# A change to a kernel

A Trainium2 kernel in Tile. Each change is traced through the code before it is run; then its result is given, and at the end why.

## The inputs

From the reference program:

~~~python
D_MODEL = 1024
BATCH = 1
SEQ = 256
DEPTH = 2
HEAD_DIM = 64
GDN_WIDTH = 3 * D_MODEL // 8
CONV_WIDTH = D_MODEL // 4
FOX_WIDTH = D_MODEL - GDN_WIDTH - CONV_WIDTH
MIX_WIDTH = GDN_WIDTH + CONV_WIDTH + FOX_WIDTH
GDN_HEADS = GDN_WIDTH // HEAD_DIM
FOX_HEADS = FOX_WIDTH // HEAD_DIM
GDN_SHORT_CONV = 4
GDN_CHUNK = 64
CONV_KERNEL = 31
FOX_BLOCK = 128
FFN_DENSE = ((8 * D_MODEL // 3 + 127) // 128) * 128
N_EXPERTS = 8
TOP_K = 2
FFN_EXPERT = 7 * D_MODEL // 2
MOE_BLOCK = 128
N_DENSE = (DEPTH + 1) // 2
N_MOE = DEPTH // 2
DEEPNORM_ALPHA = (2 * DEPTH) ** 0.25
DEEPNORM_BETA = (8 * DEPTH) ** -0.25
LN_EPS = 1e-5
NORM_EPS = 1e-6
IN_SIZES = (GDN_WIDTH, GDN_WIDTH, GDN_WIDTH, GDN_HEADS, GDN_HEADS, GDN_WIDTH,
            2 * CONV_WIDTH,
            FOX_WIDTH, FOX_WIDTH, FOX_WIDTH, FOX_HEADS)
IN_COLS = sum(IN_SIZES)
GRID_W = 64
CTX_LEN = 256
N_MIXERS = 4
Q_BLOCK = 128
ROPE_BASE = 10000.0
EPS = 1e-6
NEG_INF = -1e30
GQA_HEADS = 16
GQA_KV_HEADS = 4
def setup_inputs(seed=0):
    out = dict(first_inputs(seed))
    for name, value in second_inputs(seed + 1).items():
        if name != "x":
            out[name + "_2"] = value
    return out
def setup_inputs(seed=0):
    import zlib
    import numpy as np
    out = dict(_drawn_inputs(seed))
    spreads = {}
    factors = {'mix_scale': 3.266,
     'gdn_norm_w': 4.116,
     'cnv_dw_b': 5.077,
     'cnv_ln_g': 4.997,
     'cnv_ln_b': 8.0,
     'norm1_g_2': 8.0,
     'norm2_g_2': 6.481,
     'ffn_conv_b_2': 7.099,
     'gqa_q_norm_g_2': 8.0,
     'gqa_k_norm_g_2': 8.0,
     'mla_q_norm_g_2': 8.0,
     'mla_kv_norm_g_2': 8.0,
     'final_norm_g_2': 2.787}
    for name, (base, spread) in spreads.items():
        noise = np.random.default_rng([zlib.crc32(name.encode()), seed]).standard_normal(out[name].shape)
        drawn = base * np.exp(spread * noise) if base else spread * noise
        out[name] = jnp.asarray(drawn.astype(out[name].dtype))
    for name, factor in factors.items():
        out[name] = (out[name] * factor).astype(out[name].dtype)
    return out
~~~

## The kernel

This version passes the check below. Parts that the changes do not touch are left out, as marked.

~~~python
from itertools import chain
from contextlib import ExitStack
import numpy as np
import concourse.bass as bass
import concourse.tile as tile
from concourse import mybir
F32 = mybir.dt.float32
R = mybir.dt.float32r
U32 = mybir.dt.uint32
AF = mybir.ActivationFunctionType
OP = mybir.AluOpType
AX = mybir.AxisListType
PSUM = bass.MemoryType.PSUM
D = 1024
T = 256
# ... lines 16 to 33 left out
BESIDE_GQA = (0, 1)
# ... lines 35 to 46 left out
def rope_tables(rot):
    t = np.arange(T)
    row = (t // 64).astype(np.float32)
    col = (t % 64).astype(np.float32)
# ... lines 51 to 59 left out
        self.at = {}
# ... lines 61 to 67 left out
        self.at[name] = (self.n, a.shape[1])
# ... lines 69 to 75 left out
    same = (i[:, None] // 64) == (i[None, :] // 64)
# ... lines 77 to 117 left out
def pack(inp):
# ... lines 119 to 140 left out
    pv.add("cc", columns(g["c_ctx_2"]))
# ... lines 142 to 151 left out
    for l in range(2):
        for n, src in (("dtb", "gdn_dt_bias"), ("fb", "fox_f_bias"), ("alog", "gdn_a_log"), ("nw", "gdn_norm_w")):
# ... lines 154 to 156 left out
            rows.parts.append(v)
    for n, v in (("gq", g["gqa_q_norm_g_2"][0]), ("gk", g["gqa_k_norm_g_2"][0])):
        for m, v in ((n, v), (n + "s", v[GSWAP])):
            rows.at[m] = (rows.n, 64)
            rows.n += 64
            rows.parts.append(v.reshape(1, -1))
# ... lines 163 to 172 left out
    A["ctx"] = g["ctx_2"].reshape(T, D)
    A["final_g"] = g["final_norm_g_2"].reshape(1, D)
# ... lines 175 to 190 left out
class Net:
    def __init__(self, tc, A, cat, pat, rat, es):
# ... lines 193 to 197 left out
        self.raw = pool("raw", RB)
# ... lines 199 to 202 left out
        self.tp = pool("tp", 2, space=PSUM)
        self.C = self.V = self.Rw = self.M = None
        self.ident = self.cp.tile([128, 128], F32, name="ident")
        nc.sync.dma_start(self.ident, A["ident"])
# ... lines 207 to 228 left out
    def load_masks(self):
        if self.M is None:
            n = self.A["masks"].shape[1]
            self.M = self.mp.tile([128, n], mybir.dt.uint8, name="M")
            raw = self.raw.tile([128, 1024], F32, tag="raw", name="raw")
            self.nc.sync.dma_start(raw[:, :n], self.A["masks"])
            self.nc.vector.tensor_copy(self.M, raw[:, :n])
# ... lines 236 to 248 left out
    def tbank(self, name="tp"):
        return self.tp.tile([128, 512], F32, tag="tp", name=name)
    def small(self, n, tag, bufs=None):
        return self.sp.tile([128, n], F32, tag=tag, name=tag, bufs=bufs)
    def raw_tile(self):
        self.turn += 1
        pool = self.more if self.more is not None and self.turn * MORE % (RB + MORE) < MORE else self.raw
        return pool.tile([128, 1024], F32, tag="raw", name="raw")
    def unit(self, src, n, parts=1):
        nc = self.nc
        raw = self.raw_tile()
        nc.sync.dma_start(raw.rearrange("p (a b) -> p a b", a=parts) if parts > 1 else raw[:, :n], src)
        return self.unit_split(raw, n)
    def unit_split(self, raw, n):
        nc = self.nc
        hi = self.wp.tile([128, 1024], R, tag="hi", name="hi")
        nc.scalar.activation(hi[:, :n], raw[:, :n], AF.Copy)
        lo = self.wp.tile([128, 1024], R, tag="lo", name="lo")
        nc.vector.tensor_tensor(lo[:, :n], raw[:, :n], hi[:, :n].bitcast(F32), OP.subtract)
        return hi, lo
    def split(self, hi, lo, src):
        self.nc.scalar.activation(hi, src, AF.Copy)
# ... lines 271 to 282 left out
    def row(self, src, pool=None, tag="raw"):
        t = (pool or self.raw).tile([128, 1024], F32, tag=tag, name="row")
        self.nc.sync.dma_start(t, src.partition_broadcast(128))
        return t
    def ln_rows(self, kind, l, pool=None, tags=("raw", "raw")):
        return [self.row(self.A[f"ln_{kind}_{n}"][l:l + 1, :], pool, tag) for n, tag in zip("gb", tags)]
# ... lines 289 to 316 left out
    def down(self, lhs, src, fin):
        for _ in self.down_steps(lhs, src, range(lhs[0].shape[1]), fin):
            pass
    def mixer(self, l, x, xT):
        nc, tc = self.nc, self.tc
        mm = nc.tensor.matmul
        with ExitStack() as es:
# ... lines 324 to 326 left out
            ident = self.ident
            h64 = lambda ap: ap.rearrange("p (h d) -> p h d", d=64)
            s64 = lambda ap: ap[:, :, None].to_broadcast([128, ap.shape[1], 64])
# ... lines 330 to 341 left out
            nat = one([128, 2, 402], "nat")
# ... lines 343 to 361 left out
            i12 = ident[:, None, :].to_broadcast([128, 12, 128])
# ... lines 363 to 372 left out
            def proj(jb):
# ... lines 374 to 378 left out
                if jb < 9:
                    a = t256()
                    nc.scalar.activation(a, ps, AF.Copy, scale=cwh[:, 4 * jb + 3:4 * jb + 4])
# ... lines 382 to 387 left out
                elif jb < 15:
                    for ro in range(2):
                        h = 2 * ((jb - 9) % 3) + ro
                        src = ps[64 * ro:64 * ro + 64, :]
                        for half in range(2 if jb >= 12 else 1):
                            rr = slice(64 * half, 64 * half + 64)
                            nc.scalar.activation((kh if jb >= 12 else qs)[rr, h, :], src, AF.Copy)
# ... lines 395 to 398 left out
                elif jb < 17:
                    nc.scalar.activation(cv[:, jb - 15, :], ps, AF.Copy)
# ... lines 401 to 404 left out
            def proj_natural(n, wsrc, dst):
# ... lines 406 to 414 left out
                for t in range(2):
                    nc.scalar.activation(dst[:, t, :], acc[t][:, :n], AF.Copy)
            def decays_log():
                S = one([128, 2, 12], "S")
                bc2 = lambda ap: ap[:, None, :].to_broadcast([128, 2, ap.shape[1]])
                nc.vector.tensor_tensor(S[:, :, 0:6], nat[:, :, 0:6], bc2(self.r(f"dtb{l}")), OP.add)
                nc.vector.tensor_tensor(S[:, :, 6:12], nat[:, :, 12:18], bc2(self.r(f"fb{l}")), OP.add)
# ... lines 422 to 443 left out
                nc.scalar.activation(beta, nat[:, :, 6:12], AF.Tanh, scale=0.5)
                nc.vector.tensor_scalar(beta, beta, 0.5, 0.5, OP.mult, OP.add)
                nc.vector.tensor_scalar(nbeta, beta, -1.0, None, OP.mult)
            def output_gate(bb):
                gt = nat[:, bb, NGATE:NGATE + 384]
# ... lines 449 to 451 left out
                nc.vector.tensor_tensor(h64(gt), h64(gt), hnw[:, None, :].to_broadcast([128, 6, 64]), OP.mult)
            def running_sums():
                b = self.tbank()
# ... lines 455 to 464 left out
            def decays(q):
                rb = self.bank()
                for j in range(4):
                    u = 4 * q + j
                    bb, h = divmod(u, 6)
                    mm(rb[:, j * 128:j * 128 + 128], G[:, bb, h:h + 1].to_broadcast([128, 128]), self.c("trib"),
# ... lines 471 to 493 left out
            def transpose_norms():
                ssT = self.tbank()
                for bb in range(2):
                    nc.tensor.transpose(ssT[:12, bb * 128:bb * 128 + 128], invn[:, 12 * bb:12 * bb + 12], ident)
                nc.scalar.activation(inv, ssT[:12, :T], AF.Copy)
            def normalise(jb):
                bcst = self.tbank()
                mm(bcst[:, :T], self.c("selb", 12)[:, jb * 128:jb * 128 + 128], inv, start=True, stop=True)
                nc.vector.tensor_tensor(qkv[:, jb, :], qkv[:, jb, :], bcst[:, :T], OP.mult)
            def natural_kv(bb, kv):
                b = self.tbank()
                for p in range(3):
                    nc.tensor.transpose(b[:, p * 128:p * 128 + 128],
                                        qkv[:, 3 + 3 * kv + p, bb * 128:bb * 128 + 128], ident)
# ... lines 508 to 513 left out
            def grown(p):
                b = self.tbank()
                for bb in range(2):
                    for ro in range(2):
                        mm(b[64 * ro:64 * ro + 64, bb * 128:bb * 128 + 128],
                           G[:, bb, 2 * p + ro:2 * p + ro + 1].to_broadcast([128, 64]), self.c("trib"), start=True, stop=True)
# ... lines 520 to 541 left out
            def fox_front(h):
                cb = self.tbank("cb")
                gf = [G[:, kb, 6 + h:7 + h].to_broadcast([128, 128]) for kb in range(2)]
# ... lines 545 to 565 left out
            def fox_turn(h):
                lg = fox.pop(h)
                pt = self.tbank()
                for o in range(0, 384, 128):
                    nc.tensor.transpose(pt[:, o:o + 128], lg[:, o:o + 128], ident)
                pts = p2.tile([128, 384], F32, tag="pts", name="pts")
                nc.scalar.activation(pts, pt[:, :384], AF.Copy)
# ... lines 573 to 591 left out
            def level_mask(n, lv, w):
                return half(self.M[:, None, n * 128:n * 128 + 128], lv, w).to_broadcast([128, 4, 64 >> lv, 1 << lv])
            def half_bank(lv):
                return self.bank()[:, :256].rearrange("p (n b m) -> p n b m", n=4, m=2 ** lv)
            def level_first(lv, q):
# ... lines 597 to 602 left out
                else:
# ... lines 604 to 606 left out
                    nc.scalar.activation(Y[:, sl, :].rearrange("p n (b m) -> p n b m", m=2 ** lv), bv, AF.Copy)
            def turned(src, q):
                b = self.bank().rearrange("p (n s) -> p n s", n=4)
                for j in range(4):
                    nc.tensor.transpose(b[:, j, :], src[:, 4 * q + j, :], ident)
                return b
            def level_turn(q):
                nc.scalar.activation(Dn[:, 4 * q:4 * q + 4, :], turned(Dp, q), AF.Copy)
# ... lines 615 to 630 left out
            def put(blk, src, sc):
                nc.scalar.activation(mh[:, blk, :], src, AF.Copy, scale=sc)
                nc.vector.scalar_tensor_tensor(ml[:, blk, :], src, sc, mh[:, blk, :].bitcast(F32), OP.mult, OP.subtract)
            def put_transposed(p, blk, src):
                b = self.tbank()
                for bb in range(2):
                    nc.tensor.transpose(b[:, bb * 128:bb * 128 + 128], src[:, bb, p * 128:p * 128 + 128], ident)
                put(blk, b[:, :T], mix()[:, blk:blk + 1])
            def conv_norm():
                cn = ub
                for bb in range(2):
                    b = self.tbank()
                    for j in range(2):
                        nc.tensor.transpose(b[:, j * 128:j * 128 + 128], cv[:, j, bb * 128:bb * 128 + 128], ident)
# ... lines 645 to 652 left out
            def conv_out(j):
                b = self.tbank()
                for bb in range(2):
                    nc.tensor.transpose(b[:, bb * 128:bb * 128 + 128], ub[:, bb, j * 128:j * 128 + 128], ident)
# ... lines 657 to 667 left out
            steps = {
                "gates": lambda: proj_natural(402, f"wing{l}", nat), "foxv": lambda: proj_natural(384, f"winv{l}", fv),
# ... lines 670 to 693 left out
            for bb in range(2):
# ... lines 695 to 703 left out
                nc.scalar.activation(wT[:, :, bb * 128:bb * 128 + 128], b[:, :384].rearrange("p (a s) -> p a s", a=3), AF.Copy)
# ... lines 705 to 708 left out
            def beside(n):
# ... lines 710 to 715 left out
            def output_norm(bb):
# ... lines 717 to 723 left out
                nc.vector.tensor_tensor(o, o, nat[:, bb, NGATE:NGATE + 384], OP.mult)
                nc.vector.tensor_tensor(h64(o), h64(o), s64(rs), OP.mult)
            for c in range(4):
# ... lines 727 to 729 left out
                if c > 0:
                    ws = self.tbank()
# ... lines 732 to 734 left out
                    beside(1)
                if c < 3:
                    up = self.tbank()
# ... lines 738 to 747 left out
                if c < 3:
                    for hf in range(2):
                        rr = slice(64 * hf, 64 * hf + 64)
                        sv = St[rr, :, rr]
                        if c > 0:
                            nc.vector.tensor_tensor(sv, sv, eg[rr, :, 64 * c + 63:64 * c + 64].to_broadcast([64, 3, 64]), OP.mult)
# ... lines 754 to 756 left out
                nc.scalar.activation(osb[rows, bb, :], ob[rows, :384], AF.Copy)
                beside(1)
# ... lines 759 to 762 left out
            beside(2)
            run(LAST[4])
            beside(3)
# ... lines 766 to 777 left out
    def ffn(self, x, xT):
# ... lines 779 to 781 left out
        with ExitStack() as es:
# ... lines 783 to 788 left out
            def down(fb, hi, lo):
# ... lines 790 to 794 left out
            for fb in range(FB):
# ... lines 796 to 808 left out
                pend.append((fb, hi, lo))
                if len(pend) > 1:
                    down(*pend.pop(0))
                self.fill(4)
            self.drain()
            down(*pend.pop(0))
# ... lines 815 to 819 left out
    def moe_unit(self, base, u, plain=False):
# ... lines 821 to 823 left out
        raw = self.raw_tile()
        self.nc.sync.dma_start(raw, src)
        return raw,
    def dense_expert(self, p, base, gate, xT, ysum):
        nc = self.nc
        xh, xl = xT
        for g in range(7):
# ... lines 831 to 848 left out
            for t in range(2):
                tb = self.tbank()
                for f in range(4):
                    nc.tensor.transpose(tb[:, f * 128:f * 128 + 128], sa[:, t, f * 128:f * 128 + 128], self.ident)
# ... lines 853 to 869 left out
    def moe(self, x, keep):
        nc, tc = self.nc, self.tc
        mm = nc.tensor.matmul
        ident = self.ident
        right = lambda es, name, bufs=1: es.enter_context(tc.tile_pool(name=name, bufs=bufs, side="right"))
        with ExitStack() as es, ExitStack() as er, ExitStack() as ex:
# ... lines 876 to 889 left out
            nc.scalar.activation(lt, lb, AF.Copy)
            lb = self.tbank()
            for t in range(2):
                nc.tensor.transpose(lb[:, 8 * t:8 * t + 8], lt[:, t * 128:t * 128 + 128], ident[:8, :8])
# ... lines 894 to 930 left out
            wide = lambda ap: ap.to_broadcast([128, 2, 8])
# ... lines 932 to 947 left out
            ysum = pb.tile([128, 2, D], F32, name="ysum")
            nc.scalar.activation(ysum, x, AF.Copy, scale=ALPHA)
# ... lines 950 to 964 left out
            def pair_turn(p, sa):
                tb = self.tbank()
                for f in range(4):
                    nc.tensor.transpose(tb[:, f * 128:f * 128 + 128], sa[:, f * 128:f * 128 + 128], ident)
# ... lines 969 to 972 left out
            def stack_turn(p, sa, tanh, tag):
                tb = self.tbank()
# ... lines 975 to 982 left out
                if tanh:
# ... lines 984 to 986 left out
                    nc.scalar.activation(hi, hf, AF.Copy, scale=0.5)
# ... lines 988 to 993 left out
            def scatter(y, n):
                pt = p.tile([128, T], R, tag="pt", name="pt", bufs=1)
                nc.scalar.activation(pt, PT[:, n, :], AF.Copy)
                for h in range(2):
# ... lines 998 to 1001 left out
                    for t in range(2):
                        b = self.tbank()
# ... lines 1004 to 1008 left out
            def first_expert():
                ya = [dp.tile([128, D], F32, name=f"ya{i}") for i in range(2)]
                for g in range(7):
                    sp, ss = dp.tile([128, 512], F32, tag="esp", name="esp"), dp.tile([128, 2, 512], F32, tag="ess", name="ess")
                    for j in range(2):
# ... lines 1014 to 1023 left out
                        nc.scalar.activation(ss[:, j, :], ab[1], AF.Copy)
# ... lines 1025 to 1031 left out
                    for h in range(2):
# ... lines 1033 to 1042 left out
                        for i in range(2):
                            if g == 0:
                                nc.scalar.activation(ya[i][:, hs], yb[i], AF.Copy)
# ... lines 1046 to 1052 left out
            with tc.tile_pool(name="moeg", bufs=1) as p:
                xnh = p.tile([128, 2, D], R, name="xnh")
                xnl = p.tile([128, 2, D], R, name="xnl")
# ... lines 1056 to 1077 left out
                for n in range(0, 9, 2):
                    w = min(2, 9 - n)
                    b = self.tbank()
                    for j in range(w):
                        for t in range(2):
                            nc.tensor.transpose(b[:, j * T + t * 128:j * T + t * 128 + 128], slot(n + j, t).bitcast(F32), ident)
                    nc.scalar.activation(PT[:, n:n + w, :], b[:, :w * T].rearrange("p (a b) -> p a b", a=w), AF.Copy)
# ... lines 1085 to 1103 left out
            def sparse_unit(q, u):
# ... lines 1105 to 1125 left out
                while len(ready) < done[0] + AHEAD and len(ready) < len(order) and order[len(ready)][0] <= len(base) - 1:
                    nq, nu = order[len(ready)]
                    plain = nq > 2 and spent[1] > spent[0] + PLAIN
                    ready.append(self.moe_unit(base[nq], nu, plain))
# ... lines 1130 to 1136 left out
            def expert(q):
# ... lines 1138 to 1141 left out
                def down(g, h, last=None):
                    for f in range(4):
                        if f == 2 and g == 5:
                            h6.append(turn(last))
# ... lines 1146 to 1149 left out
                def up(g, last):
                    h = None
                    sa = p.tile([128, 2, 512], F32, tag="esa", name="esa")
                    for j in range(2):
# ... lines 1154 to 1162 left out
                        if not pairs:
                            nc.scalar.activation(sa[:, j, :], ab, AF.Copy)
# ... lines 1165 to 1173 left out
                for g in range(7):
                    sa, h = up(g, last)
                    if last is not None:
                        down(g - 1, h, sa)
                    last = sa
                    if g == 3 and q < 7:
                        base.append(load_base(q + 1))
                down(6, h6[0])
# ... lines 1182 to 1199 left out
    def context_project(self, pool, nat, va):
        self.nc.sync.dma_start(self.ctx, self.A["ctx"].rearrange("(t p) d -> p t d", p=128))
        W = self.split_tile(pool, [128, NK, T], "cgT")
        yield 0, 0, 2, 6
        for _ in self.modulated_steps(pool, [self.ctx[:, t, :] for t in range(2)], W, 0, 0, 0, "cc"):
            yield 0.9, 1, 0
        for q in (2, 0, 1):
            for _ in self.natural_steps(W, self.A["gqain"][4 * q:4 * q + 4], 512, 1, lambda _, t, a: self.gqa_keep(nat, va, q, t, a)):
                yield 2.6, 1.1, 1
    def context(self, keep, right):
        self.ctx = right(keep[0], "ctx").tile([128, 2, D], F32, name="ctx")
        kv = right(keep[1], "ctxkv")
        va = kv.tile([128, 2, 256], F32, name="gva")
        self.ctx_y = kv.tile([128, 2, D], F32, name="ctxy")
        keys = self.gqa_keys(kv)
        self.ctx_kv = keys, va
        with ExitStack() as es:
            nat = self.gqa_tiles(right(es, "ctxn"))
            with ExitStack() as ep:
                yield from self.context_project(right(ep, "ctxp", 2), nat, va)
            pool = right(es, "ctxa", 2)
            yield from self.key_steps(pool, nat, 0, keys)
            for a in (0, 8):
                yield from self.query_steps(pool, nat, 0, a)
            yield from self.context_attend(pool, nat, keys, va, self.ctx)
        S = [self.ctx[:, t, :] for t in range(2)]
        with ExitStack() as es:
            pool = right(es, "ctxo")
            W = self.split_tile(pool, [128, NK, T], "cw")
            for k in range(0, NK, 2):
                self.transposed_pair(self.ctx, W, 0, k)
                yield 0.5, 0.6, 0
            self.nc.sync.dma_start(self.ctx, self.A["ctx"].rearrange("(t p) d -> p t d", p=128))
            row = self.gate_row(pool, self.column(0, 2, "cc"))
            yield 1.7, 0, 2
            for _ in self.half_down(W, self.A["gqaout"], (0, 1), lambda t, h, a: self.gate_add(pool, row, S[t], h, a)):
# ... lines 1236 to 1238 left out
    def context_ffn(self, es, right, S):
        nc = self.nc
        pool = right(es, "ctxf", 2)
        yacc = self.ctx_y
        H = {}
        def down(f, h):
            hs = slice(h * 512, h * 512 + 512)
            wh, wl = self.unit(self.A["dn0"][f:f + 2, :, hs].rearrange("f p d -> p f d"), 1024, 2)
            for t in range(2):
# ... lines 1248 to 1252 left out
                if f == 0:
                    nc.scalar.activation(yacc[:, t, hs], acc, AF.Copy)
# ... lines 1255 to 1257 left out
        with ExitStack() as ew:
            hT = self.split_tile(right(ew, "ctxw"), [128, NK, T], "cfT")
            with ExitStack() as em:
                for _ in self.modulated_steps(right(em, "ctxm"), S, hT, 0, 0, 1, "cc"):
                    yield 0.9, 1, 0
            for fb in range(FB):
# ... lines 1264 to 1267 left out
                    for k in range(NK):
                        w = slice(k * 128, k * 128 + 128)
                        self.mm3(ps[j], wh[:, w], wl[:, w], hT[0][:, k, :], hT[1][:, k, :], k == 0, k == NK - 1)
                        if k % 4 == 3:
                            yield 1.3, 0.6, 0.5
                H[fb] = self.glu(pool, 0, fb, ps, True)
                yield 0, 2.3, 0
                if fb > 2 and fb % 2:
                    yield from down(fb - 3, 0)
                elif fb > 3:
                    yield from down(fb - 4, 1)
# ... lines 1279 to 1287 stand in the diff
                y, x = self.ctx_y[:, t, h:h + 512], self.ctx[:, t, h:h + 512]
                nc.vector.tensor_tensor(y, y, row[:, h:h + 512], OP.mult)
                nc.vector.tensor_tensor(x, x, y, OP.add)
                yield
    def natural(self, *a, **k):
        for _ in self.natural_steps(*a, **k):
            pass
    def natural_steps(self, hT, src, n, groups, emit, tiles=(0, 1), nk=NK, kk=2, ahead=()):
        hi, lo = hT
        step = (n + 511) // 512
        w = n // step
        for q in range(groups):
            acc = {t: [self.bank() for _ in range(step)] for t in tiles}
            for u in range(nk // kk):
                wh, wl = self.unit_split(ahead[u], kk * n) if q == 0 and u < len(ahead) else self.unit(src[q * (nk // kk) + u], kk * n)
                for j in range(kk):
                    k = kk * u + j
# ... lines 1305 to 1342 left out
    def ada(self, todo):
# ... lines 1344 to 1346 left out
        def columns(l, sec, h, acc):
            n = len(acc)
            rows = self.tbank()[:n, :]
# ... lines 1350 to 1358 left out
        for l, sec, vecs in todo:
            for h in range(2):
                acc = {v: self.adap.tile([128, 512], F32, tag="acc" + v, name="acc" + v) for v in vecs}
                for u in range(4):
                    raw = self.ada_unit(l, sec, u, h)
                    for j in range(2):
                        for v in vecs:
                            r = raw[:, j * 512:j * 512 + 512]
# ... lines 1367 to 1377 left out
    def column(self, *key):
        while key not in self.mod:
            next(self.side)
        return self.mod[key]
# ... lines 1382 to 1390 left out
    def silus(self):
# ... lines 1392 to 1394 left out
        for i, v in enumerate(("c", "cc")):
            self.silu[v] = self.silus2[:, :, i]
            self.nc.scalar.activation(self.silu[v], self.v(v), AF.Silu)
    def ada_products(self, l, sec):
        nc = self.nc
        cols = {v: self.cp.tile([128, NK], F32, name=f"ada{l}{sec}{v}") for v in ("c", "cc")}
        acc = {}
        for h in range(2):
            acc[h] = self.bank("ada")[:2, :]
            for u in range(4):
                raw = self.ada_unit(l, sec, u, h)
                for j in range(2):
                    nc.tensor.matmul(acc[h], self.silus2[:, 2 * u + j, :], raw[:, j * 512:j * 512 + 512], start=u + j == 0, stop=u + j == 4)
                yield
        last = [self.ada_turn(l, sec, h, acc[h], cols, self.raw.tile([128, 1024], F32, tag="raw", name="arow")[:2, :512])
# ... lines 1410 to 1418 left out
    def ada_turn(self, l, sec, h, rows, cols, row):
        nc = self.nc
        n = len(cols)
        nc.scalar.activation(row, rows, AF.Copy)
        yield
        b = self.tbank()
        for k in range(4):
            nc.tensor.transpose(b[:, n * k:n * k + n], row[:, k * 128:k * 128 + 128], self.ident[:n, :n])
# ... lines 1427 to 1429 left out
    def ada_unit(self, l, sec, u, h):
        raw = self.raw.tile([128, 1024], F32, tag="raw", name="raw")
        self.nc.sync.dma_start(raw.rearrange("p (k d) -> p k d", k=2),
                               self.A[f"ada{l}"][sec, 2 * u:2 * u + 2, :, h * 512:h * 512 + 512].rearrange("k p d -> p k d"))
        return raw
    def ada_column(self, l, sec, h, out, b):
        nc = self.nc
        o = slice(4 * h, 4 * h + 4)
        at = sec * NK + 4 * h
        col = out[:, o]
        nc.vector.tensor_tensor(col, b, self.v(f"adab{l}")[:, at:at + 4], OP.add)
        if sec in (1, 4):
            nc.vector.scalar_tensor_tensor(col, col, 1.0, self.v(f"n{1 if sec == 1 else 2}{l}")[:, o], OP.add, OP.mult)
    ADA0 = [(0, s, ("c", "cc")) for s in (3, 4, 5)]
    ADA1 = [(1, s, ("c",)) for s in (2, 3, 4, 5)]
    def adas(self, todo):
        with self.tc.tile_pool(name="ada", bufs=2) as self.adap:
            self.side = self.ada(todo)
            self.drain()
    def gate_row(self, pool, col, tag="grow"):
        nc = self.nc
        g = pool.tile([128, 1024], F32, tag=tag, name="grow", bufs=RB if tag == "raw" else 1)
        for h in range(2):
            b = self.tbank()
            for k in range(4):
                nc.tensor.matmul(b[:, k * 128:k * 128 + 128], col[:, 4 * h + k:4 * h + k + 1].to_broadcast([128, 128]), self.ident,
                                 start=True, stop=True)
            nc.scalar.activation(g[:, h * 512:h * 512 + 512], b, AF.Copy)
        return g
    def gate_add(self, pool, g, x, h, acc):
        nc = self.nc
        hs = slice(h * 512, h * 512 + 512)
        tmp = pool.tile([128, 512], F32, tag="gtmp", name="gtmp", bufs=1)
        nc.vector.tensor_tensor(tmp, acc, g[:, hs], OP.mult)
        nc.vector.tensor_tensor(x[:, hs], x[:, hs], tmp, OP.add)
    def rms_rows(self, pool, src, n, tag):
        nc = self.nc
        sq = pool.tile([128, n], F32, tag=tag, name=tag, bufs=1)
        ss = self.small(1, "rss")
        nc.scalar.activation(sq, src, AF.Square, accum_out=ss)
        nc.vector.tensor_scalar(ss, ss, 1.0 / n, 1e-6, OP.mult, OP.add)
        self.pow_m_half(ss, 1)
        return ss
# ... lines 1473 to 1475 left out
    def modulated_steps(self, pool, xs, hT, at, l, which, v):
        nc = self.nc
        gs, sh = self.column(l, 3 * which + 1, v), self.column(l, 3 * which, v)
        dg = []
        for x in xs:
            rs = self.rms_rows(pool, x, D, "sqx")
            d = self.sp.tile([128, 128], F32, tag="diag", name="diag", bufs=2)
            nc.vector.tensor_scalar(d, self.ident, rs, None, OP.mult)
            dg.append(d)
        n = len(xs) * 128
        for k in range(0, NK, 2):
            b = self.tbank()
# ... lines 1488 to 1491 left out
            f = pool.tile([128, 2, T], F32, tag="modf", name="modf", bufs=2) if len(hT) > 1 else hT[0][:, k:k + 2, at:at + n]
# ... lines 1493 to 1497 left out
    def rotate(self, pool, out, src, cos, sin, rot, heads, tag):
# ... lines 1499 to 1501 left out
        for part in range(2):
# ... lines 1503 to 1505 left out
            for w in range(2):
                nc.vector.tensor_tensor(o[:, :, w, :], a[:, :, 1 - w, :], sn[:, None, w, :].to_broadcast([128, heads, q]), OP.mult)
        nc.vector.tensor_tensor(out, src, cos[:, None, :].to_broadcast([128, heads, rot]), OP.mult)
        nc.vector.tensor_tensor(out, out, t2, OP.add)
    def gqa_keep(self, nat, va, q, t, acc):
        nc = self.nc
        if q < 2:
            nc.scalar.activation(nat[t][:, 8 * q:8 * q + 8, :].rearrange("p h d -> p (h d)"), acc, AF.Copy)
        else:
            nc.scalar.activation(nat[t][:, 16:20, :].rearrange("p h d -> p (h d)"), acc[:, :256], AF.Copy)
            nc.scalar.activation(va[:, t, :], acc[:, 256:], AF.Copy)
# ... lines 1517 to 1520 left out
    def head_norm(self, pool, n, t, s, a, b):
# ... lines 1522 to 1535 left out
        else:
            nc.vector.tensor_tensor(sq, n, self.r(gn)[:, None, :].to_broadcast([128, m, 64]), OP.mult)
        nc.vector.tensor_tensor(n, sq, rs[:, :, None].to_broadcast([128, m, 64]), OP.mult)
    def query_steps(self, pool, nat, s, a):
        for t in range(2):
            self.head_norm(pool, nat[t], t, s, a, a + 8)
            yield 0, 2.4, 0
# ... lines 1543 to 1550 left out
    def key_steps(self, pool, nat, s, keys):
        nc = self.nc
        kh, kl = keys
        for t in range(2):
            self.head_norm(pool, nat[t], t, s, 16, 20)
            yield 0, 1.5, 0
        b = self.tbank()
        for j in range(2):
            for t in range(2):
                nc.tensor.transpose(b[:, j * T + t * 128:j * T + t * 128 + 128],
                                    nat[t][:, 16 + 2 * j:18 + 2 * j, :].rearrange("p h d -> p (h d)"), self.ident)
        bv = b.rearrange("p (j t) -> p j t", j=2)
        for ro in range(2):
            src = bv[64 * ro:64 * ro + 64]
            for half in range(2):
                rr = slice(64 * half, 64 * half + 64)
                nc.scalar.activation(kh[rr, ro:4:2, :], src, AF.Copy)
                nc.vector.tensor_tensor(kl[rr, ro:4:2, :], src, kh[rr, ro:4:2, :].bitcast(F32), OP.subtract)
        yield 0.5, 2.5, 0
    def attend(self, pool, oT, at, heads, logits, value, nb, beside, prepare, copies, after):
# ... lines 1571 to 1574 left out
        def score(h):
# ... lines 1576 to 1580 left out
            for t in range(2):
# ... lines 1582 to 1584 left out
                p = pool.tile([128, n], F32, tag="prob", name="prob", bufs=PROB)
                nc.scalar.activation(p, s, AF.Exp, bias=nm[:, t:t + 1], accum_out=sums[h // 8][:, t, h % 8:h % 8 + 1])
                P[h].append(p)
        def turn(h):
            ps = P.pop(h)
            pt = PT[h] = pool.tile([128, 2, nb, 128], F32, tag="pT", name="pT")
            for t in range(2):
                tb = self.tbank()
                for kb in range(nb):
                    nc.tensor.transpose(tb[:, kb * 128:kb * 128 + 128], ps[t][:, kb * 128:kb * 128 + 128], self.ident)
                copies[t](pt[:, t, :, :], tb[:, :n].rearrange("p (a b) -> p a b", a=nb))
        def mix(h):
# ... lines 1597 to 1607 left out
            on = pool.tile([128, 2, 512], F32, tag="on", name="on", bufs=1)
            for t in range(2):
                nc.vector.tensor_tensor(on[:, t, :].rearrange("p (h d) -> p h d", d=64), ob[g][t].rearrange("p (h d) -> p h d", d=64),
                                        sm[:, t, :, None].to_broadcast([128, 8, 64]), OP.mult)
# ... lines 1612 to 1614 left out
            for k in range(0, 4, 2):
                b = self.tbank()
                for j in range(2):
                    for t in range(2):
                        nc.tensor.transpose(b[:, (2 * j + t) * 128:(2 * j + t + 1) * 128],
                                            on[:, t, (k + j) * 128:(k + j + 1) * 128], self.ident)
                d = slice(4 * g + k, 4 * g + k + 2)
                self.split(oT[0][:, d, at:at + T], oT[1][:, d, at:at + T], b.rearrange("p (a t) -> p a t", a=2))
        for i in range(-3, heads + 1):
# ... lines 1624 to 1628 left out
            if i >= 0:
                next(beside, None)
    def head_pair(self, pool, nat, h):
        nc = self.nc
        b = self.tbank("qT")
        for t in range(2):
            nc.tensor.transpose(b[:, t * 128:t * 128 + 128], nat[t][:, h:h + 2, :].rearrange("p h d -> p (h d)"), self.ident)
        qs = []
        for ro in range(2):
            q = pool.tile([128, T], R, tag="gq", name="gq", bufs=4)
            src = b[64 * ro:64 * ro + 64, :T]
            nc.scalar.activation(q[:64], src, AF.Copy)
            nc.vector.tensor_tensor(q[64:], src, q[:64].bitcast(F32), OP.subtract)
            qs.append(q)
        return qs
    def gqa_attend(self, pool, oT, at, nat, keys, values, beside, after):
        nc = self.nc
        odd = []
        def prepare(h):
            if h % 2 == 0:
                odd.extend(self.head_pair(pool, nat, h))
# ... lines 1650 to 1658 left out
        self.attend(pool, oT, at, 16, logits, lambda h, kb: values[kb // 2][:, kb % 2, (h // 4) * 64:(h // 4) * 64 + 64], 4, beside,
                    prepare, (nc.scalar.copy, nc.scalar.copy), after)
    def context_attend(self, pool, nat, kv, va, out):
# ... lines 1662 to 1664 left out
        def prepare(h):
            if h % 2 == 0:
                Q[h], Q[h + 1] = self.head_pair(pool, nat, h)
# ... lines 1668 to 1681 left out
        def turn(h):
            p = P.pop(h)
            tb = self.tbank()
            for t in range(2):
                for kb in range(2):
                    nc.tensor.transpose(tb[:, (2 * t + kb) * 128:(2 * t + kb + 1) * 128], p[:, t, kb * 128:kb * 128 + 128], self.ident)
            pt = PT[h] = pool.tile([128, 4, 128], F32, tag="cpT", name="cpT")
            nc.scalar.copy(pt, tb.rearrange("p (a b) -> p a b", a=4))
        def mix(h):
# ... lines 1691 to 1697 left out
            if h % 4 == 3:
                nc.vector.reciprocal(sm, sm)
                o = slice((h // 4) * 256, (h // 4) * 256 + 256)
                nc.vector.tensor_tensor(out[:, :, o].rearrange("p t (h d) -> p t h d", d=64), ob.rearrange("p (t h d) -> p t h d", t=2, d=64),
                                        sm[:, :, :, None].to_broadcast([128, 2, 4, 64]), OP.mult)
# ... lines 1703 to 1710 left out
    def transposed_pair(self, x, hT, at, k):
        b = self.tbank()
        for j in range(2):
            for t in range(2):
                self.nc.tensor.transpose(b[:, (2 * j + t) * 128:(2 * j + t + 1) * 128], x[:, t, (k + j) * 128:(k + j + 1) * 128], self.ident)
# ... lines 1716 to 1724 left out
    def glu(self, pool, l, fb, ps, tanh=False):
# ... lines 1726 to 1728 left out
        for j in range(2):
# ... lines 1730 to 1735 left out
            c.append(cv)
        hi = pool.tile([128, T], R, tag="chi", name="chi", bufs=4)
        lo = pool.tile([128, T], R, tag="clo", name="clo", bufs=4)
        if tanh:
# ... lines 1740 to 1743 left out
            nc.scalar.activation(hi, c[0], AF.Copy, scale=0.5)
# ... lines 1745 to 1750 left out
    def conv_ffn(self, pool, l, S, hT, fill=0, beside=None):
        acc = [[self.bank("acc") for _ in range(2)] for _ in range(2)]
        pend = []
        def down(fb, hi, lo):
# ... lines 1755 to 1759 left out
        for fb in range(FB):
# ... lines 1761 to 1763 left out
            pend.append((fb, *self.glu(pool, l, fb, ps)))
            if len(pend) > 2:
                down(*pend.pop(0))
            self.fill(fill)
        row = self.gate_row(pool, self.column(l, 5, "c"))
        ws = [self.unit(self.A[f"dn{l}"][fb], 1024) for fb, _, _ in pend]
        for t in range(2):
            tk = slice(t * 128, t * 128 + 128)
            for h in range(2):
# ... lines 1773 to 1775 left out
                self.gate_add(pool, row, S[t], h, acc[t][h])
        if beside:
            beside()
    def lora(self, pool, nat, n, gcol, hT, at=0):
        nc = self.nc
        hi, lo = hT
        for a in nat:
# ... lines 1783 to 1785 left out
        for k in range(n // 128):
            b = self.tbank()
            for t in range(2):
                nc.tensor.transpose(b[:, t * 128:t * 128 + 128], nat[t][:, k * 128:k * 128 + 128], self.ident)
            nc.scalar.activation(hi[:, k, tk], b[:, :T], AF.Copy, scale=gcol[:, k:k + 1])
            nc.vector.scalar_tensor_tensor(lo[:, k, tk], b[:, :T], gcol[:, k:k + 1], hi[:, k, tk].bitcast(F32), OP.mult, OP.subtract)
    def mla_latent(self, pool, xs, hT, v, ck):
        ws = [self.unit(self.A["mlakv"][u], 576) for u in range(4)]
        self.modulated(pool, xs, hT, 0, 1, 0, v)
        self.natural_tiles(hT, ws, 288, lambda t, a: self.nc.scalar.activation(ck[t], a, AF.Copy), (0, 1))
# ... lines 1796 to 1800 left out
    def second(self, x, out, keep):
        nc, tc = self.nc, self.tc
        with ExitStack() as es:
# ... lines 1804 to 1806 left out
            S = [self.ctx[:, 0, :], self.ctx[:, 1, :], x[:, 0, :], x[:, 1, :]]
# ... lines 1808 to 1810 left out
            self.gqa_layer(S[2:], W, keep[1], lambda pool: self.mla_latent(pool, S[:2], C, "cc", ck))
# ... lines 1812 to 1816 left out
    def gqa_layer(self, S, W, keep, after):
        tc = self.tc
        with ExitStack() as es:
            with ExitStack() as e2:
                pool = e2.enter_context(tc.tile_pool(name="gqa", bufs=2))
                nat, keys, va = self.gqa_tiles(pool), self.gqa_keys(pool), pool.tile([128, 2, 256], F32, name="gva", bufs=1)
                beside = chain(*(self.ada_products(1, sec) for sec in BESIDE_GQA))
                for _ in range(10):
                    next(beside)
                self.rotations(pool)
                self.modulated(pool, S, W, 0, 0, 0, "c")
                project = lambda q, ahead=(): self.natural(W, self.A["gqain"][4 * q:4 * q + 4], 512, 1,
                                                           lambda _, t, a: self.gqa_keep(nat, va, q, t, a), ahead=ahead)
                project(2, self.ahead)
                k = self.key_steps(pool, nat, 1, keys)
                next(k), next(k)
                project(0)
                for _ in k:
                    pass
                for _ in self.query_steps(pool, nat, 1, 0):
                    pass
                project(1)
# ... lines 1839 to 1845 stand in the diff
            keep.close()
    def mla_layer(self, S, W, C, cck):
        nc, tc = self.nc, self.tc
        with ExitStack() as es:
            p1 = es.enter_context(tc.tile_pool(name="mlakv", bufs=1))
            va = p1.tile([128, 4, D], F32, name="mva")
            cT = self.split_tile(p1, [128, 2, 2 * T], "ckT")
            qT = self.split_tile(p1, [128, 3, T], "cqT")
            K = [[self.split_tile(p1, [128, 2 * T], f"mk{i}{ro}") for ro in range(2)] for i in range(2)]
            with ExitStack() as e2:
                self.adap = e2.enter_context(tc.tile_pool(name="ada1", bufs=2))
# ... lines 1857 to 1864 left out
            with ExitStack() as e2:
# ... lines 1866 to 1868 left out
                kb = self.tbank()
                for t, c in enumerate((*cck, *ck)):
# ... lines 1871 to 1876 left out
                    nc.tensor.transpose(kb[:32, t * 128:t * 128 + 128], kr, self.ident)
                cq = [pool.tile([128, 384], F32, tag="cq", name="cq") for _ in range(2)]
                ws = [self.unit(self.A["mlaq"][u], 768) for u in range(4)]
                self.natural_tiles(W, ws, 384, lambda t, a: nc.scalar.activation(cq[t], a, AF.Copy), (0, 1))
# ... lines 1881 to 1889 left out
            def prepare(h):
                if h % 2 == 0:
# ... lines 1892 to 1907 left out
                    table = lambda a: rot[a:a + 32, None, :].to_broadcast([32, 2, T])
                    nc.scalar.activation(f[:64], qb[:64], AF.Copy, scale=QKD ** -0.5)
# ... lines 1910 to 1914 left out
                    self.split(qh[:QKD], ql[:QKD], f[:QKD])
                    ready.extend((qh[:, ro * T:ro * T + T], ql[:, ro * T:ro * T + T], *ks[ro]) for ro in range(2))
                return ready.pop(0)
            def logits(h, qk):
                qh, ql, kh, kl = qk
                def f(t, s):
                    tk = slice(t * 128, t * 128 + 128)
                    self.mm3(s, qh[:QKD, tk], ql[:QKD, tk], kh[:QKD], kl[:QKD], True, True)
                return f
            first = [prepare(h) for h in range(2)]
            self.mla_values(cT, va, 1)
            row = []
# ... lines 1927 to 1933 stand in the diff
            for _ in down:
                pass
    def finish(self, S, out):
        nc = self.nc
        with ExitStack() as es:
            pool = es.enter_context(self.tc.tile_pool(name="fin", bufs=2))
            g = self.row(self.A["final_g"])
            for t in range(2):
                rs = self.rms_rows(pool, S[t], D, "fsq")
                nc.vector.scalar_tensor_tensor(S[t], S[t], rs, g, OP.mult, OP.mult)
                nc.sync.dma_start(out[t * 128:t * 128 + 128, :], S[t])
    def prepare(self):
# ... lines 1946 to 1948 left out
    def load_x(self):
        x = self.xp.tile([128, 2, D], F32, tag="x", name="x")
# ... lines 1951 to 1979 left out
def kernel(**inputs):
# ... lines 1981 to 1985 left out
    out = nc.dram_tensor("out_0_dram", (T, D), F32, kind="ExternalOutput").ap()
# ... lines 1987 to 1990 left out
    return r.results[0]["out_0_dram"].reshape(1, T, D)
~~~

## The check

Each version is built for the chip and then run in the instruction-level simulator with its race detector on. The run must end, and the outputs must be finite and agree with the reference within bounds. A version can fail by a data race, a semaphore race, a deadlock, NaN or inf, wrong values, a read of memory that it has not written, or a refusal by the build. The simulator fills memory that was never written with NaN and refuses most reads of bytes that still belong to an earlier tile. Tile gives a tile its slot at its first write; tiles of one tag take their slots in the order in which the code first writes them, while other ready work may be reordered; a deadlock over slots is found when the kernel is built.

## Change 1, to the kernel above

~~~diff
--- before.py
+++ after.py
@@ -1279,9 +1279,9 @@
         yield from down(FB - 4, 1)
         for h in range(2):
             yield from down(FB - 2, h)
-    def context_add(self):
-        nc = self.nc
-        row = self.gate_row(self.raw, self.column(0, 5, "cc"), "raw")
+    def context_add(self, pool):
+        nc = self.nc
+        row = self.gate_row(pool, self.column(0, 5, "cc"))
         yield
         for t in range(2):
             for h in range(0, D, 512):
@@ -1839,7 +1839,7 @@
                 row = self.gate_row(pool, self.column(0, 2, "c"))
                 down = self.half_down(W, self.A["gqaout"], (0, 1), lambda t, h, a: self.gate_add(pool, row, S[t], h, a))
                 self.gqa_attend(pool, W, 0, nat, [self.ctx_kv[0], keys], [self.ctx_kv[1], va],
-                                chain(self.query_steps(pool, nat, 1, 8), self.context_add(), beside), down)
+                                chain(self.query_steps(pool, nat, 1, 8), self.context_add(pool), beside), down)
                 for _ in chain(beside, down):
                     pass
                 after(pool)
@@ -1927,7 +1927,7 @@
             def gate():
                 for _ in range(8):
                     yield
-                row.append(self.gate_row(self.raw, self.column(1, 2, "c"), "raw"))
+                row.append(self.gate_row(pool, self.column(1, 2, "c")))
             down = self.half_down(oT, self.A["mlaout"], (0, 1), lambda t, h, a: self.gate_add(pool, row[0], S[t], h, a))
             self.attend(pool, oT, 0, 16, logits, lambda h, kb: va[:, kb, h * 64:h * 64 + 64], 4, gate(),
                         lambda h: first[h] if h < 2 else prepare(h), (nc.vector.tensor_copy, nc.scalar.copy), down)
~~~

### Trace

1. Hunks, in order.
 - `context_add` gains `pool`. Its gate row moves from `self.raw`, tag "raw", to `pool`, tag "grow" (`gate_row`'s default), shape [128, 1024] F32, 4 KiB per partition.
 - `gqa_layer` passes its `pool` to `context_add`, which runs inside the `beside` chain of `gqa_attend`.
 - `mla_layer`'s `gate()` moves its gate row from raw to `pool`, tag "grow".
 - In all three, `gate_row` still takes `tbank` tiles, tag "tp", from a PSUM pool of 2 slots.

2. Slot count of the new tag. The line is `g = pool.tile([128, 1024], F32, tag=tag, name="grow", bufs=RB if tag == "raw" else 1)`. With tag "raw" there were RB slots; with "grow" there is one. Does the gqa pool already hold a "grow" tile? Yes: `row = self.gate_row(pool, self.column(0, 2, "c"))` stands just above the `gqa_attend` call, with the same `pool`. Call it G1, and the row inside `context_add` G2. They share a single slot, and G1 is written first in code order.

3. Lifetime of G1. It is read by `self.gate_add(pool, row, S[t], h, a)`, the emit function of `down = self.half_down(W, self.A["gqaout"], ...)`. `down` is a generator over W, the attention output, and is passed as `after`. After the attention, `for _ in chain(beside, down): pass` exhausts it. G1 is released only after all its readers, the last gate_add included. That gate_add needs the accumulated output projection, so it needs W for every head.

4. Moment of G2. `attend` runs `for i in range(-3, heads + 1)`, and with `i >= 0` does `next(beside, None)`. The chain is `query_steps(pool, nat, 1, 8)`, then `context_add`, then `beside`. `query_steps` yields after each of two `head_norm` calls, plus whatever lines 1543 to 1550 add. It must supply queries for heads 8 to 15 in time, so it ends well before head 8 is prepared. `context_add` then calls `gate_row` in its first step, mid-attention. Many heads are still to be scored, turned and mixed.

5. Can G2's write simply slip later? Tile may reorder ready work, so the two ScalarE copies `nc.scalar.activation(g[:, h * 512:h * 512 + 512], b, AF.Copy)` could wait for G1's release without blocking independent ScalarE work. A wait on the slot alone therefore does not prove a cycle. The question is what those copies hold meanwhile.

6. PSUM slots held. `gate_row`, h = 0: `b = self.tbank()`, four matmuls fill it, and the copy into G2 is its reader. h = 1: a second `tbank`, the same. The matmuls read only `col` and `ident`, so nothing holds them back except tp slots. The pool is `self.tp = pool("tp", 2, space=PSUM)`, two slots. Both are now taken by b0 and b1, and neither is freed before its copy writes G2.

7. Who needs tp next? In `turn(h)`: `tb = self.tbank()` for t = 0 and 1, with transposes of `ps[t]`. Tiles of one tag are first written in code order, so turns that follow `gate_row` cannot take tp slots ahead of b0 and b1. The next `tb` needs b0 released. The later `b = self.tbank()` that transposes `on` into W is in the same line, as is `head_pair`'s `tbank("qT")`.

8. Closing the ring: the copy of b0 into G2 waits for G1's slot. G1 waits for the last `gate_add`. That waits for projection matmuls on W. W's later heads wait for `turn` and for the split from a `tbank`. Those wait for a tp slot, held by b0. No member can go first. Could `down` be finished before `gate_row` in code? No: group 1's `on` does not exist until head 15, and `chain(beside, down)` still drains it afterwards. The hidden body of `half_down` cannot change that the final sum needs every head. The previous raw tag avoided this, because G2 rotated through raw slots independent of G1.

9. Correctness of `context_add` otherwise: `row[:, h:h + 512]` reads only G2, and `self.ctx[:, t, h:h + 512]` is unchanged. Operands stay SBUF F32, legal for VectorE. No value fault.

10. `mla_layer`: `gate()` yields 8 times, then appends the row, and `row[0]` is read by `down` later. In the printed lines it is the only "grow" tile in this pool, so no second owner appears. It adds 4 KiB per partition there. The pool's total is in lines left out, so a space overflow can be neither formed nor excluded. For the gqa pool there is no growth, since "grow" already had its one slot.

11. Weighing. The G1/G2 cycle is certain on every schedule, because it rests on one "grow" slot and two tp slots. The build should find it. The `mla_layer` space is only a possibility. The forecast is a deadlock over slots at build.

Verdict before the run: it deadlocks (chance of passing: 3 in 100).

### Result

The version deadlocked.

~~~text
DeadlockException: Deadlock detected!
Tile raw_32701 (needed by I-32702, InstDMACopy from kernel.py::1432) is waiting for a slot of tag 'raw' (without tag= or offset=, a tile's tag is its name) of pool 'raw' (bufs=5); all of that tag's slots are held by arow_31634, raw_32512, raw_32565, raw_32607, raw_32658.
Tile grow_32207 (needed by I-32213, InstActivation from kernel.py::1457) is waiting for a slot of tag 'grow' (without tag= or offset=, a tile's tag is its name) of pool 'gqa' (bufs=1); all of that tag's slots are held by grow_32011.
Tile qT_32220 (needed by I-32221, InstMatmult from kernel.py::1635) is waiting for a slot of tag 'tp' of pool 'tp' (bufs=2); all of that tag's slots are held by tp_32208, tp_32214.
Tile prob_32276 (needed by I-32277, InstActivation from kernel.py::1586) is waiting for a slot of tag 'prob' (without tag= or offset=, a tile's tag is its name) of pool 'gqa' (bufs=4); all of that tag's slots are held by prob_32176, prob_32184, prob_32236, prob_32244.
If the tiles on a line above must be live at the same time, raise bufs= for their tag or give some of them another tag.
  line 1987, in kernel: with tile.TileContext(nc) as tc:
~~~

## Trying a fix

Step 8 found this ring: grow_32207 (G2) waits for grow_32011 (G1) in pool gqa, bufs=1, while tp_32208 and tp_32214 hold both slots that qT_32220 needs. G2 needs another slot; tag "sqx", also 4 KiB, is idle in the rest of the attention and likely costs no space.

~~~diff
--- before.py
+++ after.py
@@ -1282,5 +1282,5 @@
     def context_add(self, pool):
         nc = self.nc
-        row = self.gate_row(pool, self.column(0, 5, "cc"))
+        row = self.gate_row(pool, self.column(0, 5, "cc"), "sqx")
         yield
         for t in range(2):
~~~

The earlier "sqx" tiles are read and released in modulated and `head_norm`, so G2 can be written soon and both tp banks drain; the next "sqx" user, mla_latent, comes after the attention. The tag keeps bufs=1 and 4 KiB, so gqa should not grow. The risks are that the left-out modulated uses another pool, and that the 4 KiB which "grow" adds in mla_layer overflow. The second weighs more. Chance of passing: 77 in 100.

The patched version passed the check.

The run confirms that with "sqx" for the second row the deadlock is gone, that the values agree and that all pools fit, the "grow" row of `mla_layer` included; the patched version was not run on a chip. The patch cures the fault and keeps both rows out of `raw`. That "sqx" is idle in the rest of the attention and costs no space was partly a guess at left-out lines, and a pass does not measure space.

## Why change 1 failed

A tile that waits for a slot, while its inputs hold slots that must be freed before the last readers of the slot's present owner can run, closes a ring. The rule comes from the message and the code. `gate_row` stood in the passing kernel too; there `context_add` passed `self.raw` and "raw", whose five slots did not depend on the first row.

On a chip. The build stops while the instructions are being ordered, so no program exists and nothing reaches a chip.

The trace in hindsight. The forecast was right. Step 6 decided it, by counting both "tp" slots as held by the copies into the second row; step 8 closed the ring. Step 7 listed several next tenants, and the message shows that the one from `head_pair` was refused. Step 4 leaned on lines 1543 to 1550, and step 8 on the unseen body of `half_down`; the reported slots agree with both. Step 10 left open the space for the "grow" row in the pool of `mla_layer`. The patched version keeps that line unchanged and passes, so the row fits and no second owner of the slot blocks it.

To carry over. When a temporary moves to another tag, check whether earlier tiles of that tag hold all its slots until after the code that creates the new one; with one slot a single tile is enough. If so, count which slots, in PSUM or SBUF, the inputs of the blocked writes hold and whether the last readers of the earlier tiles need them.
